# Final row-block output path and staging of feed-forward weight loads behind accumulating DMAs

A Trainium2 kernel in raw Bass, reviewed for correctness before it was run.

## The reference

~~~python
import jax, jax.numpy as jnp
from jax import lax
import numpy as np
D_MODEL = 1024
BATCH = 1
SEQ = 512
DEPTH = 1
MIX_WIDTH = D_MODEL
N_BRANCH = 3
CONV_A_K = 3
CONF_K = 31
CHUNK = 128
SGU_HEADS = 8
SGU_HEAD_DIM = MIX_WIDTH // SGU_HEADS
D_FF = 4 * D_MODEL
EPS = 1e-6
IN_COLS = 3 * MIX_WIDTH + 2 * MIX_WIDTH + 2 * MIX_WIDTH + N_BRANCH * D_MODEL
SPLITS = tuple(int(s) for s in np.cumsum([MIX_WIDTH] * 7 + [D_MODEL] * 2))
kernel_name = "hybrid_conv_sgu_gated_block"
def rms_norm(x, g):
    xf = x.astype(jnp.float32)
    y = xf * lax.rsqrt(jnp.mean(xf * xf, axis=-1, keepdims=True) + EPS)
    return (y * g.astype(jnp.float32)).astype(x.dtype)
def layer_norm(x, g, b):
    xf = x.astype(jnp.float32)
    mu = jnp.mean(xf, axis=-1, keepdims=True)
    var = jnp.mean(jnp.square(xf - mu), axis=-1, keepdims=True)
    y = (xf - mu) * lax.rsqrt(var + EPS)
    return (y * g.astype(jnp.float32) + b.astype(jnp.float32)).astype(x.dtype)
def causal_dwconv(x, w):
    k, c = w.shape
    return lax.conv_general_dilated(
        x, w[:, None, :].astype(x.dtype), window_strides=(1,), padding=[(k - 1, 0)],
        dimension_numbers=("NWC", "WIO", "NWC"), feature_group_count=c)
def spatial_gating(u, v, ln_g, ln_b, ws, bs):
    b, s, w = v.shape
    v = layer_norm(v, ln_g, ln_b).reshape(b, s // CHUNK, CHUNK, SGU_HEADS, SGU_HEAD_DIM)
    causal = jnp.tril(jnp.ones((CHUNK, CHUNK), dtype=bool))
    ws_c = jnp.where(causal[None], ws, jnp.zeros_like(ws))
    mixed = jnp.einsum("hts,bcshd->bcthd", ws_c, v) + jnp.transpose(bs)[:, :, None]
    return u * mixed.reshape(b, s, w)
def hybrid_mixer(xn, w_in, conv_a_w, conf_dw_w, conf_dw_b, conf_ln_g, conf_ln_b,
                 sgu_ln_g, sgu_ln_b, sgu_ws, sgu_b, w_branch, w_out):
    z = xn @ w_in
    a_h, a_b, a_c, c_a, c_g, s_u, s_v, g_a, g_c, g_s = jnp.split(z, SPLITS, axis=-1)
    y_a = a_b * causal_dwconv(a_c * a_h, conv_a_w)
    y_c = causal_dwconv(c_a * jax.nn.sigmoid(c_g), conf_dw_w) + conf_dw_b
    y_c = jax.nn.silu(layer_norm(y_c, conf_ln_g, conf_ln_b))
    y_s = spatial_gating(jax.nn.gelu(s_u), jax.nn.gelu(s_v), sgu_ln_g, sgu_ln_b, sgu_ws, sgu_b)
    merged = (jax.nn.sigmoid(g_a) * (y_a @ w_branch[0])
              + jax.nn.sigmoid(g_c) * (y_c @ w_branch[1])
              + jax.nn.sigmoid(g_s) * (y_s @ w_branch[2]))
    return merged @ w_out
def setup_inputs(seed: int = 0) -> dict:
    key = jax.random.key(seed)
    ks = jax.random.split(key, 24)
    n = jax.random.normal
    f32 = jnp.float32
    def gain(k, shape):
        return 1.0 + 0.05 * n(k, shape, f32)
    return {
        "x": n(ks[0], (BATCH, SEQ, D_MODEL), f32),
        "norm_mix_pre": gain(ks[1], (DEPTH, D_MODEL)),
        "norm_mix_post": gain(ks[2], (DEPTH, D_MODEL)),
        "norm_ffn_pre": gain(ks[3], (DEPTH, D_MODEL)),
        "norm_ffn_post": gain(ks[4], (DEPTH, D_MODEL)),
        "w_in": n(ks[5], (DEPTH, D_MODEL, IN_COLS), f32) * D_MODEL ** -0.5,
        "conv_a_w": n(ks[6], (DEPTH, CONV_A_K, MIX_WIDTH), f32) * CONV_A_K ** -0.5,
        "conf_dw_w": n(ks[7], (DEPTH, CONF_K, MIX_WIDTH), f32) * CONF_K ** -0.5,
        "conf_dw_b": 0.02 * n(ks[8], (DEPTH, MIX_WIDTH), f32),
        "conf_ln_g": gain(ks[9], (DEPTH, MIX_WIDTH)),
        "conf_ln_b": 0.02 * n(ks[10], (DEPTH, MIX_WIDTH), f32),
        "sgu_ln_g": gain(ks[11], (DEPTH, MIX_WIDTH)),
        "sgu_ln_b": 0.02 * n(ks[12], (DEPTH, MIX_WIDTH), f32),
        "sgu_ws": n(ks[13], (DEPTH, SGU_HEADS, CHUNK, CHUNK), f32) * CHUNK ** -0.5,
        "sgu_b": 1.0 + 0.1 * n(ks[14], (DEPTH, SGU_HEADS, CHUNK), f32),
        "w_branch": n(ks[15], (DEPTH, N_BRANCH, MIX_WIDTH, D_MODEL), f32) * MIX_WIDTH ** -0.5,
        "w_out": n(ks[16], (DEPTH, D_MODEL, D_MODEL), f32) * D_MODEL ** -0.5,
        "w_ff1": n(ks[17], (DEPTH, D_MODEL, D_FF), f32) * D_MODEL ** -0.5,
        "w_ff2": n(ks[18], (DEPTH, D_FF, D_MODEL), f32) * D_FF ** -0.5,
    }
def reference(x, norm_mix_pre, norm_mix_post, norm_ffn_pre, norm_ffn_post, w_in, conv_a_w,
              conf_dw_w, conf_dw_b, conf_ln_g, conf_ln_b, sgu_ln_g, sgu_ln_b, sgu_ws, sgu_b,
              w_branch, w_out, w_ff1, w_ff2):
    for l in range(DEPTH):
        h = rms_norm(x, norm_mix_pre[l])
        m = hybrid_mixer(h, w_in[l], conv_a_w[l], conf_dw_w[l], conf_dw_b[l], conf_ln_g[l],
                         conf_ln_b[l], sgu_ln_g[l], sgu_ln_b[l], sgu_ws[l], sgu_b[l],
                         w_branch[l], w_out[l])
        x = x + rms_norm(m, norm_mix_post[l])
        h = rms_norm(x, norm_ffn_pre[l])
        f = jnp.square(jax.nn.relu(h @ w_ff1[l])) @ w_ff2[l]
        x = x + rms_norm(f, norm_ffn_post[l])
    return x
_drawn_inputs = setup_inputs
def setup_inputs(seed=0):
    import zlib
    import numpy as np
    out = dict(_drawn_inputs(seed))
    spreads = {}
    factors = {'conf_dw_b': 4.471,
     'conf_ln_g': 2.931,
     'conf_ln_b': 8.0,
     'sgu_ln_g': 4.687,
     'sgu_ln_b': 8.0}
    for name, (base, spread) in spreads.items():
        noise = np.random.default_rng([zlib.crc32(name.encode()), seed]).standard_normal(out[name].shape)
        drawn = base * np.exp(spread * noise) if base else spread * noise
        out[name] = __import__('jax').numpy.asarray(drawn.astype(out[name].dtype))
    for name, factor in factors.items():
        out[name] = (out[name] * factor).astype(out[name].dtype)
    return out
~~~

## The kernel before

This version passed the check below.

Parts that the change does not touch are left out, as marked.

~~~python
from contextlib import ExitStack
import concourse.bass as bass
from concourse import mybir
F32 = mybir.dt.float32
F32R = mybir.dt.float32r
ALU = mybir.AluOpType
ACT = mybir.ActivationFunctionType
P = 128
D = 1024
SEQ = 512
KT = D // P
CH = SEQ // P
HALF = D // 2
CONV_A = 3
CONF_K = 31
PAD = CONF_K - 1
QUARTERS = 4
EPS = 1e-6
ROOT_D = 32
assert ROOT_D ** 2 == D
RING = 4
RAW = 2
WARM, WARM_AGAIN = 20, 6
V_BLOCKS = ((0, 0), (0, 1), (0, 2), (1, 0), (1, 1), (1, 2), (0, 3), (1, 3), (2, 0), (2, 1), (2, 2), (2, 3),
            (3, 0), (3, 1), (3, 2), (3, 3))
V_TURNS = {(0, 1): 1, (1, 2): 2, (2, 1): 3}
COL_A = 0
COL_CONF = COL_A + CONV_A
COL_CONF_B = COL_CONF + CONF_K
COL_LN_G = COL_CONF_B + 1
COL_LN_B = COL_LN_G + 1
COL_SGU_G = COL_LN_B + 1
COL_SGU_B = COL_SGU_G + 1
COLS = COL_SGU_B + 1
ROW_MIX_PRE, ROW_MIX_POST, ROW_FFN_PRE, ROW_FFN_POST = range(4)
U_V = 0
U_MIX = U_V + 2 * CH
PER_TILE = 6
U_GATE = U_MIX + PER_TILE * KT
U_OUT = U_GATE + 3 * 2 * KT
U_FF = U_OUT + KT
HALF_T = SEQ // 2
UP, DOWN = 0, 1
ORDER = ((1, 2, 5, 3, 6, 7, 4), (5, 1, 2, 3, 6, 7, 4))
PER_BLOCK = 2 * len(ORDER[UP])
PER_QUARTER = 2 * PER_BLOCK
UNITS = U_FF + QUARTERS * PER_QUARTER
BLOCK_UNITS = KT
SET_OF = {1: "11", 2: "12", 4: "22", 5: "22-21", 3: "21+12-11-22", 6: "21-22-11", 7: "11-21"}
X_DONE = {"11": 4, "12": 4, "22": 7, "22-21": 8, "21+12-11-22": 9, "21-22-11": 10, "11-21": 11}
H_ORDER = ("22", "22-21", "11", "12", "21+12-11-22", "21-22-11", "11-21")
H_SLOT = {"22": 4, "22-21": 0, "11-21": 0, "11": 1, "21-22-11": 1, "12": 2, "21+12-11-22": 3}
LOADED = {1: (0, 0), 2: (1, 0), 3: (1, 1), 5: (0, 0)}
ADDED = {5: (0, 1), 6: (1, 1), 4: (1, 0), 7: (0, 1)}
SLOTS = 10
def slot_of(f, product):
    return {1: 0, 2: 2, 3: 6, 7: 6}.get(product, 8 if f == DOWN else 4)
def ff_unit(q, f, product, h):
    return U_FF + q * PER_QUARTER + f * PER_BLOCK + 2 * ORDER[f].index(product) + h
def piece_of(u):
    q, n = divmod(u - U_FF, PER_QUARTER)
    f, n = divmod(n, PER_BLOCK)
    return q, f, ORDER[f][n // 2], n % 2
def stands_alone(u):
    return piece_of(u)[:3] == (QUARTERS - 1, DOWN, 7)
def is_loaded(u):
    return piece_of(u)[2] in LOADED or stands_alone(u)
def by_dma(u):
    return piece_of(u)[2] in (5, 6, 4) or stands_alone(u)
def ff_slot(u):
    _, f, product, h = piece_of(u)
    return (4 if stands_alone(u) else slot_of(f, product)) + h
def earlier_in_slot(u):
    return [v for v in range(U_FF, u) if ff_slot(v) == ff_slot(u)]
def ff_loads(u):
    many = sum(is_loaded(v) for v in earlier_in_slot(u))
    return 16 * (U_FF // RAW + 2 * many + 1 if ff_slot(u) < RAW else many + 1)
def side_loads(q, f):
    return 16 * (U_FF // RAW + 2 * (2 * q + f) + 2)
def sums_beside(q, f, h):
    return 2 * (2 * q + f) + h + 1
def sums_in_slot(u):
    return 16 * (sum(by_dma(v) for v in earlier_in_slot(u)) + 1)
def source(u, added=False):
    q, f, product, h = piece_of(u)
    k_half, n_half = (ADDED if added else LOADED)[3 if not added and stands_alone(u) else product]
    if f == DOWN:
        k_half = 1 - k_half
    at = 2 * (2 * k_half + n_half) if f == UP else CH * n_half + 2 * k_half
    return U_FF + (2 * q + f) * BLOCK_UNITS + at + h
def up_bank(q, product):
    return 4 if product == 2 else 2 * (q % 2) if product in (1, 6, 7, 4) else 2 - 2 * (q % 2)
def down_bank(q, product):
    return 6 if product == 2 else up_bank(q, product)
ON_TOP_OF = {6: 1, 7: 6, 4: 7, 3: 5}
ADDS = {1: (1, 0, 1), 2: (1, 0, 1), 5: (0, 1, -1), 3: (1, 1, -1), 6: (1, 1, -1), 7: (0, 1, -1), 4: (0, 0, 1)}
FIRST_SUMS = tuple((0, product) for product in (5, 1, 3, 4))
def is_read(q, product):
    return product != 2 or q == QUARTERS - 1
def sums_after(q, product, t):
    earlier = sum(2 * is_read(p, n) for p in range(q) for n in ORDER[DOWN])
    for n in ORDER[DOWN]:
        if n == product:
            return earlier + t + 1
        earlier += 2 * is_read(q, n)
SOURCE = {"22": "22", "11": "11", "12": "12", "22-21": "22", "11-21": "21", "21-22-11": "11",
          "21+12-11-22": "12"}
FINAL = (2, 3, 0, 1)
ADDED_ROWS = (2, 3)
SQUARES = ((2, 0), (3, 0), (2, 1), (3, 1), (0, 1), (1, 1), (0, 0), (1, 0))
LAST_PRODUCT = {(1, 0): 2, (1, 1): 6, (0, 1): 7, (0, 0): 4}
TAPS_OWN = (4, 4, 3, 4)
TAPS_NEXT = (3, 3)
N_OWN, N_NEXT = sum(TAPS_OWN), sum(TAPS_NEXT)
N_LATE = CONF_K - 1 - N_OWN - N_NEXT
BLOCKS = ((0, 0), (1, 0), (2, 0), (0, 1), (1, 1), (2, 1), (3, 0), (3, 1))
BLOCK_PIECES = ([(n, piece) for n in range(2) for piece in range(CH - 1)] +
                [(n, CH - 1) for n in range(2)] +
                [(n, piece) for n in range(2, len(BLOCKS)) for piece in range(CH)])
class Count:
    def __init__(self, first, i=None, per=0):
        self.first, self.i, self.per = first, i, per
    def plus(self, n):
        return Count(self.first + n, self.i, self.per)
    def times(self, n, more=0):
        here = n * self.first + more
        return here if self.i is None else self.i * (n * self.per) + here
    @property
    def ring(self):
        return self.first % RING
    @property
    def raw(self):
        return self.first % RAW
    def loads(self):
        here = 16 * (self.first // RAW + 1)
        return here if self.i is None else self.i * (16 * self.per // RAW) + here
def build(nc, x_d, units_d, cols_d, rows_d, ws_d, bs_d, out_d):
    kept_d = nc.dram_tensor("mixed_kept", (SEQ, D), F32, kind="Internal").ap()
    with ExitStack() as ctx:
        place = {}
        def sb(name, shape, dt=F32):
            place[name] = -(-nc.sbuf_base // 32) * 32
            return ctx.enter_context(nc.sbuf_tensor(name, shape, dt))
        def over(name, shape, first, skip=0, dt=F32):
            return nc.alloc_sbuf_tensor_at(name, shape, dt, offset=place[first] + 4 * skip)
        def sem(name):
            return ctx.enter_context(nc.semaphore(name))
        raw = sb("raw", [P, RAW, D])
        w_hi = sb("w_hi", [P, RING, D], F32R)
        w_lo = sb("w_lo", [P, RING, D], F32R)
        b_hi = sb("b_hi", [P, KT, SEQ], F32R)
        b_lo = sb("b_lo", [P, KT, SEQ], F32R)
        a_hi = sb("a_hi", [P, KT, SEQ], F32R)
        a_lo = sb("a_lo", [P, KT, SEQ], F32R)
        c_hi = sb("c_hi", [P, KT, SEQ], F32R)
        c_lo = sb("c_lo", [P, KT, SEQ], F32R)
        wide = sb("wide", [P, CH * D])
        by_token = wide[:, :].rearrange("p (c n) -> p c n", c=CH)
        merged = wide[:, :].rearrange("p (k t) -> p k t", k=KT)
        glu = sb("glu", [P, KT, PAD + SEQ])
        glu_flat = glu[:, :, :].rearrange("p k t -> p (k t)")
# ... lines 162 to 189 left out
        ps = ctx.enter_context(nc.psum_tensor("ps", [P, 8, 512], F32))
# ... lines 191 to 213 left out
        h_of = {"22": plain("h22", "duo"), "21": plain("h21", "y_a"), "11": plain("h11", "conf", 0),
                "12": plain("h12", "conf", 1)}
        back = over("back", [P, CH, D], "b_hi")
        end = over("end", [P, 4, D], "b_lo")
        end_row = end[:, 0, :]
# ... lines 219 to 280 left out
        block_done = sem("block_done")
        mixed_in = sem("mixed_in")
        x_copied = sem("x_copied")
        x_hi_ready = sem("x_hi_ready")
        x_lo_ready = sem("x_lo_ready")
        x_diff = sem("x_diff")
        mixed_kept = [sem(f"mixed_kept{n}") for n in range(CH)]
        back_loaded = sem("back_loaded")
        end_row_loaded = sem("end_row_loaded")
        kept = sem("kept")
        joined = sem("joined")
        rectified = sem("rectified")
        hidden = sem("hidden")
        hidden_diff = sem("hidden_diff")
        set_hi_ready = sem("set_hi_ready")
        set_lo_ready = sem("set_lo_ready")
        tile_done = sem("tile_done")
        mlp_sum = sem("mlp_sum")
        out_weighted = sem("out_weighted")
        end_root = sem("end_root")
        end_rstd = sem("end_rstd")
        out_ready = sem("out_ready")
        out_stored = sem("out_stored")
        out_added = sem("out_added")
        out_scaled = sem("out_scaled")
        def block_whole(engine, c, half, before, first_unit):
            if c < CH - 1:
                engine.wait_ge(block_done, before + BLOCKS.index((c, half)) + 1)
            else:
                engine.wait_ge(unit_done, first_unit + CH * (half + 1))
        block = ctx.enter_context(nc.Block())
        @block.sync
        def _(sp):
            def load(unit, slot):
                sp.dma_start(raw[:, slot, :], units_d[unit]).then_inc(raw_loaded[slot], 16)
            def x_load(c):
                sp.dma_start(resid[:, c, :], x_d[c * P:(c + 1) * P, :]).then_inc(x_loaded[c], 16)
            x_load(0)
            sp.dma_start(row[0], rows_d[ROW_MIX_PRE:ROW_MIX_PRE + 1, :].to_broadcast([P, D])
                         ).then_inc(rows_loaded, 16)
            for slot in range(RAW):
                load(slot, slot)
            x_load(1)
            for slot in range(RAW):
                sp.wait_ge(w_lo_ready, slot + 1)
                load(RAW + slot, slot)
                x_load(2 + slot)
            sp.dma_start(cols[:, :, :], cols_d).then_inc(cols_loaded, 16)
            with sp.Fori(2, U_FF // RAW) as i:
                for slot in range(RAW):
                    sp.wait_ge(w_lo_ready, i * RAW + (slot - RAW + 1))
                    load(i * RAW + slot, slot)
            def ff_load(q, f, product):
                for h in range(2):
                    u = ff_unit(q, f, product, h)
                    slot = ff_slot(u)
                    if earlier_in_slot(u) and slot < RAW:
                        sp.wait_ge(summed, sums_beside(q, f, h) - 2)
                    elif earlier_in_slot(u):
                        sp.wait_ge(w_lo_ready, earlier_in_slot(u)[-1] + 1)
                    elif slot < 2:
                        sp.wait_ge(w_lo_ready, u - RAW + 1)
                    elif slot < 4:
                        sp.wait_ge(spatial_done, KT)
                        sp.wait_ge(a_step, 3 * KT)
                        sp.wait_ge(s_step, 3 * KT)
                    elif slot < 6:
                        sp.wait_ge(y_c_lo, KT)
                    elif slot < 8:
                        sp.wait_ge(mixed_in, 4 * CH)
                    else:
                        sp.wait_ge(mixed_kept[CH - 2 + h], 16)
                        sp.wait_ge(sumsq_ready, 4 * CH)
                    sp.dma_start(slots[slot], units_d[source(u)]).then_inc(raw_loaded[slot], 16)
            def side_load(q, f):
                for h in range(2):
                    sp.wait_ge(w_lo_ready, ff_unit(q, f, 1, h) + 1)
                    sp.dma_start(slots[h], units_d[source(ff_unit(q, f, 7, h), added=True)]
                                 ).then_inc(raw_loaded[h], 16)
            ff_load(0, UP, 1)
            ff_load(0, UP, 2)
            ff_load(0, UP, 5)
            for c in range(CH):
                if c == CH - 1:
                    ff_load(0, UP, 3)
                sp.wait_ge(mixed_in, 4 * c + 4)
                kept = out_d if c in ADDED_ROWS else kept_d
                sp.dma_start(kept[c * P:(c + 1) * P, :], resid[:, c, :]).then_inc(mixed_kept[c], 16)
            side_load(0, UP)
            def behind_sums(q, f, product):
                u = ff_unit(q, f, product, 1)
                sp.wait_ge(raw_added[ff_slot(u)], sums_in_slot(u))
            for q in range(QUARTERS):
                if q == 1:
                    behind_sums(0, DOWN, 6)
                if q:
                    for product in (5, 1, 2, 3):
                        if (q, product) == (1, 2):
                            behind_sums(0, DOWN, 4)
                        ff_load(q, UP, product)
                    side_load(q, UP)
                for product in (5, 1, 2, 3):
                    if q == 0 and product == 5:
                        behind_sums(0, UP, 6)
                    elif q == 0 and product == 1:
                        behind_sums(0, DOWN, 5)
                    ff_load(q, DOWN, product)
                if q < QUARTERS - 1:
                    side_load(q, DOWN)
                else:
                    ff_load(q, DOWN, 7)
            sp.wait_ge(unit_done, ff_unit(QUARTERS - 1, UP, 4, 1) + 1)
            for c in range(CH):
                sp.wait_ge(mixed_kept[c], 16)
            sp.dma_start(end_row, rows_d[ROW_FFN_POST:ROW_FFN_POST + 1, :].to_broadcast([P, D])
                         ).then_inc(end_row_loaded, 16)
            sp.dma_start(back[:, 0:2, :], kept_d[0:2 * P, :].rearrange("(c p) n -> p c n", p=P)
                         ).then_inc(back_loaded, 16)
            for n, c in enumerate(FINAL):
                if c in ADDED_ROWS:
                    continue
                for half in range(2):
                    sp.wait_ge(out_ready, 2 * (n - len(ADDED_ROWS)) + half + 1)
                    w = slice(half * HALF, (half + 1) * HALF)
                    sp.dma_start(out_d[c * P:(c + 1) * P, w], by_token[:, c, w]).then_inc(out_stored, 16)
            sp.wait_ge(out_stored, 16 * 2 * (CH - len(ADDED_ROWS)))
            sp.wait_ge(out_added, 16 * len(ADDED_ROWS))
        @block.gpsimd
        def _(pool):
            nc.gpsimd.memset(power[:, :], -0.5).then_inc(consts_ready, 1)
            nc.gpsimd.memset(ident[:, :], 0.0).then_inc(consts_ready, 1)
            nc.gpsimd.memset(mean_of[:, :], 1.0 / D).then_inc(consts_ready, 1)
            nc.gpsimd.memset(ones[:, :].bitcast(F32), 1.0).then_inc(consts_ready, 1)
            pool.wait_ge(consts_ready, 4)
            nc.gpsimd.affine_select(out=ident[:, :], in_=ident[:, :], compare_op=ALU.not_equal,
                                    fill=1.0, base=0, pattern=[[-1, P]],
                                    channel_multiplier=1).then_inc(consts_ready, 1)
            steps = 0
            def inverse_rms(n, column, second=None):
                nonlocal steps
                pool.wait_ge(sumsq_ready, max(column, second or 0) + 1)
                other = 0.0 if second is None else sumsq[:, second:second + 1]
                nc.gpsimd.tensor_scalar(meansq[:, n:n + 1], sumsq[:, column:column + 1], other, EPS,
                                        ALU.add, ALU.add).then_inc(meansq_step, 1)
                steps += 1
                pool.wait_ge(meansq_step, steps)
                nc.gpsimd.tensor_tensor(rstd[:, n:n + 1], meansq[:, n:n + 1], power[:, 0:1],
                                        ALU.pow).then_inc(rstd_ready, 1)
            for c in range(CH):
                inverse_rms(c, c)
            def load_spatial(j, slot):
                pool.dma_start(ws_raw[:, slot, :], ws_d[j]).then_inc(spatial_loaded[slot], 16)
                pool.dma_start(bs_row[:, slot, :],
                               bs_d[j:j + 1, :].to_broadcast([P, P])).then_inc(spatial_loaded[slot], 16)
            def mask_spatial(slot, loads):
                pool.wait_ge(spatial_loaded[slot], loads)
                nc.gpsimd.affine_select(out=ws_raw[:, slot, :], in_=ws_raw[:, slot, :],
                                        compare_op=ALU.is_ge, fill=0.0, base=0, pattern=[[1, P]],
                                        channel_multiplier=-1).then_inc(ws_masked, 1)
            for j in range(2):
                load_spatial(j, j)
            pool.wait_ge(bn_ready, 3 * CH)
            nc.gpsimd.tensor_scalar(v_rstd[:, 0, :], mv[:, :, 1], 1.0, EPS, ALU.mult,
                                    ALU.add).then_inc(v_rstd_ready, 1)
            pool.wait_ge(v_rstd_ready, 1)
            nc.gpsimd.tensor_tensor(v_rstd[:, 1, :], v_rstd[:, 0, :], power[:, :],
                                    ALU.pow).then_inc(v_rstd_ready, 1)
            for j in range(KT):
                if j >= 2:
                    pool.wait_ge(s_step, 3 * (j - 1))
                    load_spatial(j, j % 2)
                mask_spatial(j % 2, 32 * (j // 2 + 1))
            for j in range(KT):
                pool.wait_ge(conf_tap, KT * (N_OWN + N_NEXT) + N_LATE * (j + 1))
                if j == 0:
                    pool.wait_ge(s_step, 3 * KT)
                    nc.gpsimd.tensor_copy(u_act[:, :], conf[:, j, :]).then_inc(chan_sum, 1)
                else:
                    pool.wait_ge(chan_sum, j)
                    nc.gpsimd.tensor_tensor(u_act[:, :], u_act[:, :], conf[:, j, :],
                                            ALU.add).then_inc(chan_sum, 1)
            for j in range(1, KT):
                pool.wait_ge(squared, j + 1)
                if j > 1:
                    pool.wait_ge(sq_sum, j - 1)
                nc.gpsimd.tensor_tensor(nrm[:, 0, :], nrm[:, 0, :], nrm[:, j, :],
                                        ALU.add).then_inc(sq_sum, 1)
            def add_block(q, f, product, halves=(0, 1)):
                for h in halves:
                    u = ff_unit(q, f, product, h)
                    slot = ff_slot(u)
                    if is_loaded(u):
                        pool.wait_ge(raw_loaded[slot], ff_loads(u))
                    else:
                        pool.wait_ge(w_lo_ready, earlier_in_slot(u)[-1] + 1)
                    pool.dma_start(slots[slot], units_d[source(u, added=True)],
                                   accum_op=ALU.add).then_inc(raw_added[slot], 16)
            for c in range(CH):
                if c == CH - 1:
                    add_block(0, UP, 5)
                inverse_rms(CH + 2 * c, CH + 3 * c, CH + 3 * c + 1)
                inverse_rms(CH + 2 * c + 1, CH + 3 * c + 2)
            for q in range(QUARTERS):
                add_block(q, UP, 6)
                if q:
                    add_block(q, UP, 4)
                else:
                    for h in range(2):
                        add_block(0, UP, 4, (h,))
                        add_block(0, DOWN, 5, (h,))
                if q == QUARTERS - 1:
                    add_block(q, DOWN, 7)
                add_block(q, DOWN, 6)
                if q < QUARTERS - 1:
                    add_block(q + 1, UP, 5)
                add_block(q, DOWN, 4)
                if q < QUARTERS - 1:
                    add_block(q + 1, DOWN, 5)
            for n, c in enumerate(FINAL):
                if n == len(ADDED_ROWS):
                    for m, added in enumerate(ADDED_ROWS):
                        pool.wait_ge(out_scaled, m + 1)
                        pool.wait_ge(mixed_kept[added], 16)
                        pool.dma_start(out_d[added * P:(added + 1) * P, :], by_token[:, added, :],
                                       accum_op=ALU.add).then_inc(out_added, 16)
                first = min(SQUARES.index((c, half)) for half in range(2))
                pool.wait_ge(sumsq_ready, 4 * CH + first + 1)
                nc.gpsimd.tensor_scalar(meansq[:, 3 * CH + n:3 * CH + n + 1],
                                        sumsq[:, 4 * CH + first:4 * CH + first + 1], EPS, 0.0,
                                        ALU.add, ALU.add).then_inc(meansq_step, 1)
        @block.scalar
        def _(act):
            def copy_hi(dst, src, scale=1.0):
                return nc.scalar.activation(dst, src, ACT.Copy, scale=scale)
            def split_hi(u, into=None, free=True):
                act.wait_ge(raw_loaded[u.raw], u.loads())
                if free and u.first >= RING:
                    act.wait_ge(unit_done, u.times(1, 1 - RING))
                copy_hi(w_hi[:, u.ring, :] if into is None else into,
                        raw[:, u.raw, :]).then_inc(w_hi_ready, 1)
            def ff_hi(u, into=None, free=True):
                slot = ff_slot(u)
                q, f, product, h = piece_of(u)
                if by_dma(u):
                    act.wait_ge(raw_added[slot], sums_in_slot(u))
                elif product == 7:
                    act.wait_ge(summed, sums_beside(q, f, h))
                else:
                    act.wait_ge(raw_loaded[slot], ff_loads(u))
                if free:
                    act.wait_ge(unit_done, u + 1 - RING)
                copy_hi(w_hi[:, u % RING, :] if into is None else into, slots[slot]).then_inc(w_hi_ready, 1)
            def after(u):
                act.wait_ge(unit_done, u.times(1, 1))
            def sum_squares(n, src, dump):
                nc.scalar.activation(dump, src, ACT.Square, scale=1 / ROOT_D,
                                     accum_out=sumsq[:, n:n + 1]).then_inc(sumsq_ready, 1)
            def turned_hi(n, c, dst, banks):
                for g in range(2):
                    act.wait_ge(turned, 2 * n + g + 1)
                    copy_hi(dst[:, 4 * g:4 * g + 4, c * P:(c + 1) * P],
                            ps[:, banks + g, :].rearrange("p (k t) -> p k t", k=4)
                            ).then_inc(act_hi_ready, 1)
            for c in range(CH):
                act.wait_ge(x_loaded[c], 16)
                sum_squares(c, resid[:, c, :].rearrange("p (b n) -> p b n", b=2),
                            ps[:, 2 * c:2 * c + 2, :])
                if c == 0:
                    split_hi(Count(0))
                elif c < CH - 1:
                    split_hi(Count(c + 1))
                    turned_hi(c, c, a_hi, 2 * c)
# ... lines 553 to 676 left out
            def x_turned(c):
# ... lines 678 to 690 left out
                if c >= 2:
                    if c == 2:
                        act.wait_ge(block_done, len(BLOCKS) - 2)
                    if c == 3:
                        act.wait_ge(unit_done, U_FF)
# ... lines 696 to 738 left out
            for q in range(QUARTERS):
                done(q, UP, 1, 0)
                if q:
                    act.wait_ge(set_lo_ready, len(H_ORDER) * q)
                keep(q, 1, "22", 0)
                split_behind(q, UP, 1, 0)
# ... lines 745 to 804 left out
                set_hi(q, "12")
                for product in ORDER[DOWN]:
                    for h in range(2):
                        if ff_unit(q, DOWN, product, h) + RING < UNITS:
                            done(q, DOWN, product, 1)
                            split_behind(q, DOWN, product, h)
                    if product == 5:
                        act.wait_ge(hidden_diff, 4 * q + 4)
# ... lines 813 to 816 left out
                    if q == QUARTERS - 1 and product == 7:
                        act.wait_ge(out_weighted, 4)
                        act.wait_ge(sumsq_ready, 4 * CH + 4)
                        for n, c in enumerate(ADDED_ROWS):
                            act.wait_ge(end_rstd, n + 1)
                            nc.scalar.activation(by_token[:, c, :], last_weighted[c], ACT.Copy,
# ... lines 823 to 838 left out
        def _(dve):
# ... lines 840 to 1126 left out
            def set_lo(q, name):
                dve.wait_ge(set_hi_ready, len(H_ORDER) * q + H_ORDER.index(name) + 1)
                lo(hs_lo[name], h_of[SOURCE[name]][:, :, :], hs_hi[name]).then_inc(set_lo_ready, 1)
            def difference(q, n, first, second):
# ... lines 1131 to 1145 left out
            def weigh(c, half):
                nc.vector.tensor_tensor(last_weighted[c][:, half_of(half)], by_token[:, c, half_of(half)],
                                        end_row[:, half_of(half)], ALU.mult).then_inc(out_weighted, 1)
            def finish(n, halves=(0, 1)):
                c = FINAL[n]
                scale = rstd[:, 3 * CH + n:3 * CH + n + 1]
                if 0 in halves:
                    dve.wait_ge(end_root, n + 1)
                    nc.vector.reciprocal(scale, scale).then_inc(end_rstd, 1)
                    if c in ADDED_ROWS:
                        return
                    dve.wait_ge(end_rstd, n + 1)
                for half in halves:
                    nc.vector.scalar_tensor_tensor(out=by_token[:, c, half_of(half)],
                                                   in0=last_weighted[c][:, half_of(half)],
                                                   scalar=scale,
                                                   in1=back[:, c, half_of(half)], op0=ALU.mult,
                                                   op1=ALU.add).then_inc(out_ready, 1)
            for q in range(QUARTERS):
# ... lines 1165 to 1227 left out
                dve.wait_ge(hidden, 4 * q + 2)
                dve.wait_ge(set_lo_ready, len(H_ORDER) * q + 1)
                difference(q, 1, "22", "21")
                split_behind(q, UP, 7, 0)
# ... lines 1232 to 1238 left out
                dve.wait_ge(hidden, 4 * q + 3)
                dve.wait_ge(hidden_diff, 4 * q + 1)
                difference(q, 2, "11", "21")
                done(q, UP, 4, 1)
                split_behind(q, UP, 4, 1)
                dve.wait_ge(hidden_diff, 4 * q + 2)
                dve.wait_ge(set_lo_ready, len(H_ORDER) * q + 3)
                minus(h_of["11"], h_of["22"], h_of["11"]).then_inc(hidden_diff, 1)
                set_lo(q, "12")
                dve.wait_ge(hidden_diff, 4 * q + 3)
                dve.wait_ge(set_lo_ready, len(H_ORDER) * q + 4)
                minus(h_of["12"], h_of["11"], h_of["12"]).then_inc(hidden_diff, 1)
                if q == 0:
                    dve.wait_ge(turned, 4 * CH)
                for n, product in enumerate(ORDER[DOWN]):
                    dve.wait_ge(tile_done, len(ORDER[DOWN]) * q + n + 1)
                    if is_read(q, product) and product != 5:
                        add_product(q, product, 0)
                    if product == 3 and q < QUARTERS - 1:
                        sum_beside(q, DOWN, 1)
                    last_set = {1: "21+12-11-22", 2: "21-22-11", 3: "11-21"}.get(product)
                    if last_set:
                        set_lo(q, last_set)
                    if product == 2 and q < QUARTERS - 1:
                        sum_beside(q, DOWN, 0)
                    if q == QUARTERS - 1 and product == 6:
                        for c in (2, 3):
                            weigh(c, 0)
                    if q == QUARTERS - 1 and product == 7:
                        dve.wait_ge(out_weighted, 4)
                        finish(0)
                        finish(1)
                    if q == QUARTERS - 1 and product == 4:
                        dve.wait_ge(mlp_sum, sums_after(q, product, 0))
                        weigh(0, 0)
                        dve.wait_ge(out_weighted, 7)
                        finish(2, (0,))
                    done(q, DOWN, product, 1)
                    if is_read(q, product) and product != 5:
                        add_product(q, product, 1)
                    for h in range(2):
                        if q == QUARTERS - 1 and product == 6:
                            dve.wait_ge(mlp_sum, sums_after(q, product, 1))
                            weigh(2 + h, 1)
                        split_behind(q, DOWN, product, h)
                    if product == 5:
                        for t in range(2):
                            add_product(q, product, t)
                    if q < QUARTERS - 1:
                        continue
                    if product == 2:
                        dve.wait_ge(end_row_loaded, 16)
                        dve.wait_ge(back_loaded, 16)
                    elif product == 7:
                        dve.wait_ge(mlp_sum, sums_after(q, product, 1))
                        for c in (0, 1):
                            weigh(c, 1)
                    elif product == 4:
                        dve.wait_ge(mlp_sum, sums_after(q, product, 1))
                        weigh(1, 0)
            finish(2, (1,))
            dve.wait_ge(out_weighted, 8)
            finish(3)
        @block.tensor
        def _(pe):
            def products(bank, left_hi, left_lo, right_hi, right_lo, first, final, on_top=False):
                nc.tensor.matmul(ps[:, bank, :], left_hi, right_hi, start=first, stop=False,
                                 skip_group_check=on_top)
                nc.tensor.matmul(ps[:, bank, :], left_hi, right_lo, start=False, stop=False,
                                 skip_group_check=on_top)
                return nc.tensor.matmul(ps[:, bank, :], left_lo, right_hi, start=False, stop=final,
                                        skip_group_check=on_top)
            def ready(u):
                pe.wait_ge(w_lo_ready, u.times(1, 1))
            def channel_unit(u, hi, low, bank, before_tile=None):
                ready(u)
                for k in range(KT):
                    if before_tile:
                        before_tile(k)
                    w = slice(k * P, (k + 1) * P)
                    mm = products(bank, w_hi[:, u.ring, w], w_lo[:, u.ring, w], hi[:, k, :], low[:, k, :],
                                  k == 0, k == KT - 1)
                mm.then_inc(unit_done, 1)
            def token_block(c, piece, hi, low, right_hi, right_lo, bank):
                for n in range(2):
                    k = 2 * piece + n
                    t, w = slice(c * P, (c + 1) * P), slice(n * HALF, (n + 1) * HALF)
                    mm = products(bank, hi[:, k, t], low[:, k, t], right_hi[:, w], right_lo[:, w],
                                  k == 0, k == KT - 1)
                return mm
            def token_unit(u, piece, half, hi, low):
                ready(u)
                for c in range(CH):
                    mm = token_block(c, piece, hi, low, w_hi[:, u.ring, :], w_lo[:, u.ring, :],
                                     half * CH + c)
                mm.then_inc(unit_done, 1)
            def turn(n, c, banks):
                pe.wait_ge(normed, n + 1)
                for g in range(2):
                    for k in range(4):
                        at = (4 * g + k) * P
                        mm = nc.tensor.transpose(ps[:, banks + g, k * P:(k + 1) * P],
                                                 by_token[:, c, at:at + P], ident[:, :])
                    mm.then_inc(turned, 1)
            def resident_products(first_unit, hi, low, second_hi, second_lo, before_piece, between):
# ... lines 1344 to 1443 left out
            def down_tile(q, product, t):
# ... lines 1445 to 1447 left out
                for k in range(CH):
                    u = ff_unit(q, DOWN, product, k // 2)
                    w = slice(k % 2 * HALF, (k % 2 + 1) * HALF)
                    mm = products(down_bank(q, product) + t, hi[:, k, at], low[:, k, at],
# ... lines 1452 to 1472 left out
            for q in range(QUARTERS):
                for product in ORDER[UP]:
                    for h in range(2):
# ... lines 1476 to 1478 left out
                        up_unit(q, product, h, (lambda: turn(2 * CH - 1, CH - 1, 2 * (CH - 1)))
                                if (q, product, h) == (0, 2, 0) else None)
                for product in ORDER[DOWN]:
                    for h in range(2):
                        ready(Count(ff_unit(q, DOWN, product, h)))
                    pe.wait_ge(set_lo_ready, len(H_ORDER) * q + H_ORDER.index(SET_OF[product]) + 1)
                    down_bank_free(q, product, 0)
                    down_tile(q, product, 0).then_inc(tile_done, 1)
                    down_bank_free(q, product, 1)
                    down_tile(q, product, 1).then_inc(unit_done, 2)
SILU_TILES = {5: (0,), 6: (1, 2, 3), 7: (4, 5, 6, 7)}
def resident(buffer, n):
    return buffer[:, 2 * n:2 * n + 2, :].rearrange("p k t -> p (k t)")
def kernel(x, norm_mix_pre, norm_mix_post, norm_ffn_pre, norm_ffn_post, w_in, conv_a_w, conf_dw_w,
# ... lines 1493 to 1524 left out
    ins = [nc.dram_tensor(name, a.shape, F32, kind="ExternalInput").ap() for name, a in arrays.items()]
    out = nc.dram_tensor("y_out", (SEQ, D), F32, kind="ExternalOutput").ap()
# ... lines 1527 to 1530 left out
~~~

## The change

The change moves token block 3 from the accumulating store to the ordinary closing path. Its residual is now kept in `kept_d`, reloaded into `back[:, 3, :]`, combined on VectorE in `finish(1)` and stored by SP, so only block 2 still uses the accumulating DMA. On the weight side, each later quarter now holds the second half of the UP product 1 load until the previous quarter's DOWN product 4 sums have landed. This keeps plain loads from competing with the accumulates that the next splits need.

~~~diff
--- before.py
+++ after.py
@@ -105,9 +105,9 @@
         earlier += 2 * is_read(q, n)
 SOURCE = {"22": "22", "11": "11", "12": "12", "22-21": "22", "11-21": "21", "21-22-11": "11",
           "21+12-11-22": "12"}
 FINAL = (2, 3, 0, 1)
-ADDED_ROWS = (2, 3)
+ADDED_ROWS = (2,)
 SQUARES = ((2, 0), (3, 0), (2, 1), (3, 1), (0, 1), (1, 1), (0, 0), (1, 0))
 LAST_PRODUCT = {(1, 0): 2, (1, 1): 6, (0, 1): 7, (0, 0): 4}
 TAPS_OWN = (4, 4, 3, 4)
 TAPS_NEXT = (3, 3)
@@ -329,10 +329,10 @@
             with sp.Fori(2, U_FF // RAW) as i:
                 for slot in range(RAW):
                     sp.wait_ge(w_lo_ready, i * RAW + (slot - RAW + 1))
                     load(i * RAW + slot, slot)
-            def ff_load(q, f, product):
-                for h in range(2):
+            def ff_load(q, f, product, halves=(0, 1)):
+                for h in halves:
                     u = ff_unit(q, f, product, h)
                     slot = ff_slot(u)
                     if earlier_in_slot(u) and slot < RAW:
                         sp.wait_ge(summed, sums_beside(q, f, h) - 2)
@@ -374,11 +374,14 @@
                 if q == 1:
                     behind_sums(0, DOWN, 6)
                 if q:
                     for product in (5, 1, 2, 3):
-                        if (q, product) == (1, 2):
-                            behind_sums(0, DOWN, 4)
-                        ff_load(q, UP, product)
+                        if product == 1:
+                            ff_load(q, UP, 1, (0,))
+                            behind_sums(q - 1, DOWN, 4)
+                            ff_load(q, UP, 1, (1,))
+                        else:
+                            ff_load(q, UP, product)
                     side_load(q, UP)
                 for product in (5, 1, 2, 3):
                     if q == 0 and product == 5:
                         behind_sums(0, UP, 6)
@@ -395,8 +398,9 @@
             sp.dma_start(end_row, rows_d[ROW_FFN_POST:ROW_FFN_POST + 1, :].to_broadcast([P, D])
                          ).then_inc(end_row_loaded, 16)
             sp.dma_start(back[:, 0:2, :], kept_d[0:2 * P, :].rearrange("(c p) n -> p c n", p=P)
                          ).then_inc(back_loaded, 16)
+            sp.dma_start(back[:, 3, :], kept_d[3 * P:4 * P, :]).then_inc(back_loaded, 16)
             for n, c in enumerate(FINAL):
                 if c in ADDED_ROWS:
                     continue
                 for half in range(2):
@@ -496,9 +500,9 @@
                 add_block(q, DOWN, 4)
                 if q < QUARTERS - 1:
                     add_block(q + 1, DOWN, 5)
             for n, c in enumerate(FINAL):
-                if n == len(ADDED_ROWS):
+                if n == 2:
                     for m, added in enumerate(ADDED_ROWS):
                         pool.wait_ge(out_scaled, m + 1)
                         pool.wait_ge(mixed_kept[added], 16)
                         pool.dma_start(out_d[added * P:(added + 1) * P, :], by_token[:, added, :],
@@ -1287,9 +1291,9 @@
                     if q < QUARTERS - 1:
                         continue
                     if product == 2:
                         dve.wait_ge(end_row_loaded, 16)
-                        dve.wait_ge(back_loaded, 16)
+                        dve.wait_ge(back_loaded, 32)
                     elif product == 7:
                         dve.wait_ge(mlp_sum, sums_after(q, product, 1))
                         for c in (0, 1):
                             weigh(c, 1)
~~~

## The check

The check is the build for the chip, then a run in the instruction-level simulator with its race detector on. The run must end, and the outputs must be finite and agree with the reference within bounds. The ways it can end:

A. it passes
B. a data race: two accesses to the same memory (SBUF, PSUM or DRAM) that nothing orders, a PSUM bank conflict among them
C. a semaphore race: a wait that different increments can meet, or an increment or clear that is not ordered with a wait and can change what the wait sees
D. deadlock or hang: instructions wait on each other for ever, whether the build finds the cycle, the simulator stops, or the run times out
E. NaN or inf turns up in an output or on the way
F. wrong values: finite, but they differ from the reference by more than the check allows
G. a read of memory that was never written or still holds another tile's data, or an access out of bounds
H. the build refuses the kernel: no space, an operand or instruction that the hardware rules do not allow, or a check of the builder such as low-precision accumulation
I. the chip stops the program with an error

## The review, before the run

**Block 3, residual in DRAM.** `kept = out_d if c in ADDED_ROWS else kept_d` now sends block 3 to `kept_d`. SP waits `mixed_kept[c] >= 16` for all four blocks before issuing the reload, so the DRAM write and read are ordered. Row 2 of `kept_d` is neither written nor read. Both sides of the new DMA are [128, 1024].

**`back_loaded`.** Two DMAs now add 32. The only visible wait is `dve.wait_ge(back_loaded, 32)`, the full total, so a partial arrival cannot satisfy it. It stands after product 2 of the last quarter. DOWN order is 5, 1, 2, 3, 6, 7, 4, so it precedes `finish(1)` at product 7.

**`finish(1)` on VectorE.** `out_weighted >= 4` covers both halves of blocks 2 and 3. `end_rstd >= 2` covers the scale. The write to `by_token[:, 3, :]` must follow ScalarE's squares of that block. The wait `end_root >= 2` should give this, as it does for blocks 0 and 1 in the version that passed. Products 7 and 4 add only to rows 0 and 1 (`ADDS` row half 0). ScalarE already overwrote `by_token` row 3 at this point before the change, so no later sum needs the old contents.

**Output counts.**
- `out_ready`: `finish(1)` gives 1 and 2, `finish(2, (0,))` gives 3, `finish(2, (1,))` gives 4, `finish(3)` gives 5 and 6. SP waits `2 * (n - 1) + half + 1`, which is 1,2 / 3,4 / 5,6 for n = 1, 2, 3. They match.
- `out_stored`: six stores give 96, and the wait is 16·2·3 = 96.
- `out_scaled`: one increment, and Pool waits for 1.
- `out_added`: 16 against 16.
- `n == 2` keeps Pool's accumulate after the two mean squares for blocks 2 and 3, so those roots are not starved. The old expression would have put it after only one.

**SP weight loads, deadlock.** At q = 1, `behind_sums(0, DOWN, 4)` waits `raw_added[9] >= 48`, the third sum in slot 9. Pool's order is DOWN 6, next-quarter UP 5, DOWN 4. The UP 5 load is issued before SP blocks. Pool's DOWN 4 then needs only the DOWN 6 split, through `w_lo_ready`. With RING = 4 that split runs behind DOWN product 2, while the next UP 1 splits run behind product 7. Nothing needed for DOWN 4 depends on the delayed UP 1 half.

At q = 2 and q = 3 the thresholds are 96 and 144 and the order is the same. The next increment on slot 9 after each threshold needs a `ff_load(q, DOWN, 5)` that comes later in SP's program. The count therefore cannot be met by the wrong sum.

**Slot reuse.** Splitting `ff_load` by halves keeps the order per slot. UP 1 at q = 1 still waits `summed >= 3` and `>= 4` before overwriting `raw[0]` and `raw[1]`. The `raw_loaded` totals do not change.

**Numerics.** Residual plus scaled row is now one fp32 multiply-add on VectorE, the same formula as blocks 0 and 1. There is no new PSUM use.

**Least trust: the bytes of `back[:, 3, :]`.** They alias `b_hi[:, 6:8, :]`, and before the change only `back[:, 0:2, :]` was loaded. SP waits for `unit_done` of the last UP unit, which frees any up-projection operand. A hidden set, a square dump or a `last_weighted` entry placed there would still be live. Those definitions are not shown.

The evidence favours a free region. `back` is declared [P, CH, D] and indexed by `c`, a layout with room for all four blocks. `end` has three rows beyond `end_row`, which can hold most of the weighted data. Elided ScalarE root code that used `len(ADDED_ROWS)` would be the other hidden risk.

Chances: A 0.76, B 0.09, C 0.02, D 0.04, E 0.01, F 0.06, G 0.01, H 0.01, I 0.00.

Forecast: A.

## The result

The version passed the check.

## An earlier try

An earlier version of this change deadlocked:

~~~text
DeadlockException: Deadlock detected!
simulate(): machine quiescent with 33 timeline(s) still parked — deadlock:
  core 0 I-1907: parked on SemWait { wait: SyncWait { sync_type: semaphore, id: 137, ant_name: Some("meansq_step"), wait_mode: sem_ge_imm, wait_value: Some(14), wait_reg: None }, receive_overhead_ns: 8 }
  core 0 I-1910: parked on DeviceAcquire { device: Engine { engine: Activation, component: WAIT_STAGE }, role: OTHER, parts: DeviceParts { mask: 65535, mode: 0 } }
  core 0 I-301: parked on SemWait { wait: SyncWait { sync_type: semaphore, id: 207, ant_name: Some("out_ready"), wait_mode: sem_ge_imm, wait_value: Some(1), wait_reg: None }, receive_overhead_ns: 0 }
  core 0 I-4417: parked on SemWait { wait: SyncWait { sync_type: semaphore, id: 205, ant_name: Some("end_root"), wait_mode: sem_ge_imm, wait_value: Some(2), wait_reg: None }, receive_overhead_ns: 7 }
  core 0 I-4419: parked on DeviceAcquire { device: Engine { engine: DVE, component: WAIT_STAGE }, role: OTHER, parts: DeviceParts { mask: 65535, mode: 0 } }
  core 0 I-4420: parked on DeviceAcquire { device: Engine { engine: DVE, component: WAIT_STAGE }, role: OTHER, parts: DeviceParts { mask: 65535, mode: 0 } }
[cut]
~~~

From that version to this one:

~~~diff
--- before.py
+++ after.py
@@ -393,18 +393,19 @@
                 else:
                     ff_load(q, DOWN, 7)
             sp.wait_ge(unit_done, ff_unit(QUARTERS - 1, UP, 4, 1) + 1)
             for c in range(CH):
                 sp.wait_ge(mixed_kept[c], 16)
             sp.dma_start(end_row, rows_d[ROW_FFN_POST:ROW_FFN_POST + 1, :].to_broadcast([P, D])
                          ).then_inc(end_row_loaded, 16)
             sp.dma_start(back[:, 0:2, :], kept_d[0:2 * P, :].rearrange("(c p) n -> p c n", p=P)
                          ).then_inc(back_loaded, 16)
+            sp.dma_start(back[:, 3, :], kept_d[3 * P:4 * P, :]).then_inc(back_loaded, 16)
             for n, c in enumerate(FINAL):
                 if c in ADDED_ROWS:
                     continue
                 for half in range(2):
                     sp.wait_ge(out_ready, 2 * (n - len(ADDED_ROWS)) + half + 1)
                     w = slice(half * HALF, (half + 1) * HALF)
                     sp.dma_start(out_d[c * P:(c + 1) * P, w], by_token[:, c, w]).then_inc(out_stored, 16)
             sp.wait_ge(out_stored, 16 * 2 * (CH - len(ADDED_ROWS)))
             sp.wait_ge(out_added, 16 * len(ADDED_ROWS))
@@ -494,19 +495,19 @@
                 if q == QUARTERS - 1:
                     add_block(q, DOWN, 7)
                 add_block(q, DOWN, 6)
                 if q < QUARTERS - 1:
                     add_block(q + 1, UP, 5)
                 add_block(q, DOWN, 4)
                 if q < QUARTERS - 1:
                     add_block(q + 1, DOWN, 5)
             for n, c in enumerate(FINAL):
-                if n == len(ADDED_ROWS):
+                if n == 2:
                     for m, added in enumerate(ADDED_ROWS):
                         pool.wait_ge(out_scaled, m + 1)
                         pool.wait_ge(mixed_kept[added], 16)
                         pool.dma_start(out_d[added * P:(added + 1) * P, :], by_token[:, added, :],
                                        accum_op=ALU.add).then_inc(out_added, 16)
                 first = min(SQUARES.index((c, half)) for half in range(2))
                 pool.wait_ge(sumsq_ready, 4 * CH + first + 1)
                 nc.gpsimd.tensor_scalar(meansq[:, 3 * CH + n:3 * CH + n + 1],
                                         sumsq[:, 4 * CH + first:4 * CH + first + 1], EPS, 0.0,
@@ -1285,19 +1286,19 @@
                             weigh(2 + h, 1)
                         split_behind(q, DOWN, product, h)
                     if product == 5:
                         for t in range(2):
                             add_product(q, product, t)
                     if q < QUARTERS - 1:
                         continue
                     if product == 2:
                         dve.wait_ge(end_row_loaded, 16)
-                        dve.wait_ge(back_loaded, 16)
+                        dve.wait_ge(back_loaded, 32)
                     elif product == 7:
                         dve.wait_ge(mlp_sum, sums_after(q, product, 1))
                         for c in (0, 1):
                             weigh(c, 1)
                     elif product == 4:
                         dve.wait_ge(mlp_sum, sums_after(q, product, 1))
                         weigh(1, 0)
             finish(2, (1,))
             dve.wait_ge(out_weighted, 8)
~~~

## Which parts matter

Each of these was run through the same check:

- the change without its part at lines 109 to 109 (from `ADDED_ROWS = (2, 3)`) of the kernel before: produced NaN or inf ("NonfiniteError: mixed_kept has 131072 nan elements, 100%")
- the change without its part at lines 399 to 399 (from `for n, c in enumerate(FINAL):`) of the kernel before: deadlocked ("DeadlockException: Deadlock detected! / simulate(): machine quiescent with 5 timeline(s) still parked — deadlock: /   core 0 I-1897: parked on SemWait { wait: SyncWait { sync_type: semaphore, id: 203, ant_name: Some("mlp_sum"), wait_mode: sem_ge_imm, wait_value: Some(45), wait_reg: None }, receive_overhead_ns: 4 }")
- the change without its part at lines 1291 to 1291 (from `dve.wait_ge(back_loaded, 16)`) of the kernel before: failed with a semaphore race ("SemaphoreRace: DVE (I-4384) waits for semaphore $193 back_loaded >= 16, which can be met by SP (I-299) (incremented it to 16) and also by SP (I-300) (incremented it to 32): on hardware the wait may pass after either.")

## Why

**Pool's place for the accumulate decided an earlier try.** `meansq_step` rises 4 times in the first `inverse_rms` loop and 8 in the second. The closing loop then brings it to 13 at n = 0 and 14 at n = 1.

The earlier try kept `if n == len(ADDED_ROWS):`, which is n = 1 once `ADDED_ROWS = (2,)`. In Pool's code order, `pool.wait_ge(out_scaled, m + 1)` then stands before the `tensor_scalar` of n = 1, which makes step 14. The ScalarE root that reads step 14 is in lines left out. The printed log parks one instruction on `meansq_step` at 14, with the Activation wait stage held up beside it.

If ScalarE's scaling of block 2 follows that root, ScalarE waits for Pool's step 14 while Pool waits for ScalarE's `out_scaled`. Pool's own parked line is not among those printed, so that half is inferred. The rest agrees: VectorE is parked on `end_root` at 2 in `finish(1)`, and SP on `out_ready` at 1. The step from that try also added the reload of block 3 and raised its wait, but neither produces step 14. With `if n == 2:`, steps 13 and 14 both precede the accumulate.

**Where block 3's residual lives.** `kept = out_d if c in ADDED_ROWS else kept_d` writes it, and SP's wait on each `mixed_kept[c]` orders the reload after it. With `ADDED_ROWS` left at `(2, 3)`, the block went to `out_d` and the reload met unwritten memory: "mixed_kept has 131072 nan elements, 100%". That is 128 × 1024, exactly one block.

**The reload and its wait hold only together.**
- Without the reload, the run deadlocked. The new `dve.wait_ge(back_loaded, 32)` stands after product 2 of the last quarter, and one DMA gives only 16. The printed waiter wants `mlp_sum` 45. That is 36 sums from three quarters, 8 from products 5, 1, 2 and 3, and the first of product 6. VectorE would issue it after the blocked wait.
- With the wait left at 16, the tool reported a semaphore race: either DMA could meet it. The Trainium skill's "DMA: Bandwidth & Descriptors" gives the reason: the engines of one DMA finish independently, so a partial count does not say which bytes have landed.

**The output counts close.** `out_ready` gives two per block for blocks 3, 0 and 1, and SP waits 1 to 6. Six stores give 96, the number in the final wait on `out_stored`.

**The weight loads hold by counting.** `behind_sums(q - 1, DOWN, 4)` waits for 48, 96 and 144 on `raw_added[9]`. Pool's DOWN 4 needs UP 5 of the next quarter loaded, and SP issues that first. It also needs the split of DOWN 6, which precedes every UP 1 split of the next quarter. The next increment on slot 9 needs a DOWN 5 load later in SP's code, so the wait cannot be met by the wrong sum. Placing this wait before `ff_load(q, UP, 5)` would close a cycle, because Pool stands at UP 5 before DOWN 4 (not run).

**Not settled.** No run leaves out the weight-load part, so whether correctness needs it is unknown. What else lives under `back[:, 3, :]`, which aliases `b_hi[:, 6:8, :]`, is in lines left out. The pass shows that no conflict was reported, but not which line orders the reuse.

## On a chip

No chip run is shown. The code waits on `mixed_kept[added]` before the accumulating store into `out_d`; the Trainium skill's "DMA: Bandwidth & Descriptors" says an accumulate beside another write of the same bytes can lose that write, and that the completion semaphore is the ordering to rely on. Nothing shown tells whether the reordered loads help on a chip.

## The review in hindsight

The forecast was right. The deciding step was the closing loop on Pool. The review said that `n == 2` keeps the accumulate after both mean squares, "so those roots are not starved", and that "The old expression would have put it after only one." The earlier try kept the old expression and deadlocked, with a waiter parked on the step that Pool had not yet issued.

Its remark on `back_loaded`, "the full total, so a partial arrival cannot satisfy it", matches the semaphore race seen when the wait was left at 16. Its line that `kept` now sends block 3 to `kept_d` names the write that the NaN run lacked; the waits on `mixed_kept[c]` were still there in that run.

One step is thinner than it reads. For the write of `by_token[:, 3, :]` after its squares, it leaned on `end_root >= 2`. Pool's visible wait for block 3 is `4 * CH + first + 1` with first = 1. That covers only the square of its first half, and `(3, 1)` stands two places later in `SQUARES`. The second half must be covered by the ScalarE root in lines left out. The review hedged with "should", and the pass agrees.

The place of least trust, the bytes of `back[:, 3, :]`, was a fair choice and caused no failure.

## What to carry to other kernels

When a list of special cases shrinks, look for every `len()` of it and ask whether that number meant the length or a position in another loop. Here the uses in SP's waits were counts and stayed, while the one in Pool's closing loop was a position and deadlocked.

When a second DMA joins a semaphore while the first can still be in flight, raise the wait to the full total in the same change, or give each DMA its own semaphore and wait. The wait without the DMA deadlocked, and the DMA without the raised wait was a semaphore race. When a block moves to another path, check that its producer now writes where the new reader looks.
